# A change to a kernel

A Trainium2 kernel in raw Bass. Each change is traced through the code before it is run; then its result is given, and at the end why.

## The inputs

From the reference program:

~~~python
D_MODEL = 1024
BATCH = 1
SEQ = 512
DEPTH = 1
DEC_BATCH = 1
DEC_SEQ = 32
PAST_LEN = 1024
CHUNK = 64
Q_BLOCK = 128
ML_CHUNK = CHUNK
ML_HEADS = 4
ML_DK = 128
ML_DV = 128
SC_W = 512
CONV_W = 3
DA_HEADS = 4
DA_DQK = 64
DA_DV = 2 * DA_DQK
BR_W = 512
N_BRANCH = 3
D_FF = 2816
EPS = 1e-6
SPLIT_SIZES = (ML_HEADS * ML_DK, ML_HEADS * ML_DK, ML_HEADS * ML_DV, ML_HEADS * ML_DV, ML_HEADS, ML_HEADS,
               SC_W, SC_W, SC_W,
               DA_HEADS * 2 * DA_DQK, DA_HEADS * 2 * DA_DQK, DA_HEADS * DA_DV,
               N_BRANCH * D_MODEL)
IN_WIDTH = sum(SPLIT_SIZES)
kernel_name = "hybrid_mlstm_shortconv_diffattn_stream_step"
_drawn_inputs = setup_inputs
def setup_inputs(seed: int = 0) -> dict:
    key = jax.random.key(seed)
    ks = jax.random.split(key, 24)
    nrm = jax.random.normal
    f = jnp.float32
    return {
        "x_prompt": nrm(ks[0], (BATCH, SEQ, D_MODEL), f),
        "x_sample": nrm(ks[1], (DEC_BATCH, DEC_SEQ, D_MODEL), f),
        "cache_k": nrm(ks[2], (DEPTH, DEC_BATCH, PAST_LEN, DA_HEADS, 2 * DA_DQK), f),
        "cache_v": nrm(ks[3], (DEPTH, DEC_BATCH, PAST_LEN, DA_HEADS, DA_DV), f),
        "state_C": 0.1 * nrm(ks[4], (DEPTH, DEC_BATCH, ML_HEADS, ML_DK, ML_DV), f),
        "state_n": 0.1 * nrm(ks[5], (DEPTH, DEC_BATCH, ML_HEADS, ML_DK), f),
        "state_m": 0.5 * nrm(ks[6], (DEPTH, DEC_BATCH, ML_HEADS), f),
        "state_conv": nrm(ks[7], (DEPTH, DEC_BATCH, CONV_W - 1, SC_W), f),
        "state_ffn": nrm(ks[8], (DEPTH, DEC_BATCH, CONV_W - 1, 2 * D_FF), f),
        "norm1": 1.0 + 0.02 * nrm(ks[9], (DEPTH, D_MODEL), f),
        "w_in": nrm(ks[10], (DEPTH, D_MODEL, IN_WIDTH), f) * D_MODEL ** -0.5,
        "b_if": jnp.stack([0.1 * nrm(ks[11], (DEPTH, ML_HEADS), f),
                           3.0 + 0.1 * nrm(ks[12], (DEPTH, ML_HEADS), f)], axis=1),
        "ml_norm": 1.0 + 0.02 * nrm(ks[13], (DEPTH, ML_HEADS, ML_DV), f),
        "w_sc_conv": nrm(ks[14], (DEPTH, CONV_W, SC_W), f) * CONV_W ** -0.5,
        "da_lambda": 0.1 * nrm(ks[15], (DEPTH, 4, DA_DQK), f),
        "da_norm": 1.0 + 0.02 * nrm(ks[16], (DEPTH, DA_DV), f),
        "w_branch": nrm(ks[17], (DEPTH, N_BRANCH, BR_W, D_MODEL), f) * BR_W ** -0.5,
        "w_out": nrm(ks[18], (DEPTH, D_MODEL, D_MODEL), f) * D_MODEL ** -0.5,
        "norm2": 1.0 + 0.02 * nrm(ks[19], (DEPTH, D_MODEL), f),
        "w_up": nrm(ks[20], (DEPTH, D_MODEL, 2 * D_FF), f) * D_MODEL ** -0.5,
        "w_fconv": nrm(ks[21], (DEPTH, CONV_W, 2 * D_FF), f) * CONV_W ** -0.5,
        "w_down": nrm(ks[22], (DEPTH, D_FF, D_MODEL), f) * D_FF ** -0.5,
        "norm_f": 1.0 + 0.02 * nrm(ks[23], (D_MODEL,), f),
    }
def setup_inputs(seed=0):
    import zlib
    import numpy as np
    out = dict(_drawn_inputs(seed))
    spreads = {}
    factors = {'state_n': 3.988,
     'state_m': 3.271,
     'ml_norm': 8.0,
     'da_norm': 7.165,
     'norm2': 2.753,
     'norm_f': 2.909}
    for name, (base, spread) in spreads.items():
        noise = np.random.default_rng([zlib.crc32(name.encode()), seed]).standard_normal(out[name].shape)
        drawn = base * np.exp(spread * noise) if base else spread * noise
        out[name] = __import__('jax').numpy.asarray(drawn.astype(out[name].dtype))
    for name, factor in factors.items():
        out[name] = (out[name] * factor).astype(out[name].dtype)
    return out
~~~

## The kernel

This version passes the check below. Parts that the changes do not touch are left out, as marked.

~~~python
import concourse.bass as bass
from concourse import mybir
from contextlib import ExitStack
F32 = mybir.dt.float32
F32R = mybir.dt.float32r
ALU = mybir.AluOpType
ACT = mybir.ActivationFunctionType
AX = mybir.AxisListType
P = 128
DM = 1024
KD = DM // P
TP, TS, PAST = 512, 32, 1024
S0 = TP
T = S0 + TS
HALF = T // 2
CUT = HALF - TS
TW = T + 4
TILES = [(0, P), (P, P), (2 * P, P), (3 * P, P), (S0, TS)]
H = 4
BW = 512
DFF = 2816
JF = DFF // P
JU = 2 * JF
EPS = 1e-6
LAM_INIT = 0.2
NEG = -1e30
KQ = 4
UNIT = KQ * P
NRAW, NSPLIT = 4, 5
AHEAD = NSPLIT - 1
W_IN_AT = dict(mq=0, mk=512, mv=1024, mo=1536, sb=2056, sc=2568, sx=3080, dq=3592, dk=4104, dv=4616)
GATES_AT, BRANCH_AT = 2048, 5128
ML_ORDER = (4, 0, 1, 2, 3)
X_ORDER = (4, 0, 1, 2, 3)
A11, A12, A22, S1, S2, S3, S4 = range(7)
LEFT = {1: A11, 2: A12, 3: S4, 4: A22, 5: S1, 6: S2, 7: S3}
T_SLOT = {5: 0, 6: 1, 7: 2, 4: 3}
QUARTER = {1: (0, 0), 2: (1, 0), 3: (1, 1)}
A21 = S4
LEFT_AT = {S1: KD + 1, S2: KD + 2, S3: KD + 3, S4: KD + 4}
def streaming_encoder_step(nc, x_prompt, x_sample, cache_k, cache_v, state_C, state_n, state_m, state_conv,
# ... lines 42 to 45 left out
    ORDER, block_of = [], {}
    def add(kind, *a):
        block_of[(kind, *a)] = len(block_of)
        ORDER.append((kind, a, block_of[(kind, *a)]))
    def unit(kind, *a):
        ORDER.append((kind, a, None))
    def prod(pair, *ws):
        for w in ws:
            add("p", pair, w)
    def tok(pair, i):
        name, jj = pair
        if i < 2:
            add("tok", (name, 2 * jj + i))
        else:
            add("tokS", pair)
# ... lines 61 to 87 left out
    clock, due = [0], []
    def at_time(time, *step):
        due.append((time, len(due), step))
    def tick(amount):
        clock[0] += amount
        for x in sorted(due):
            if x[0] <= clock[0]:
                due.remove(x)
                unit(*x[2])
    at_time(1, "left", 3)
    at_time(2, "rows", 2)
    for u in range(5):
        t0 = 32 + 9 * u
        for dt, sub in ((0, "lw"), (1, "s"), (1, "w"), (2, "qi"), (2, "pt"), (2, "kw"), (4, "n"), (5, "rd"), (6, "sq"),
                        (6, "c"), (6, "rr"), (7, "hn"), (8.9, "h"), (10, "hm")):
            at_time(t0 + dt, "ml", sub, u)
        if ML_ORDER[u] >= 3:
            at_time(t0 + 10, "ml", "out", u)
# ... lines 106 to 116 left out
    def put(pair, w):
        prod(pair, w)
        if w == 3:
            c = clock[0] + 1
            for dt, name, sub in ((1, "mo", "tanh"), (2, "mo", "y"), (3, "mo", "hi"), (3, "mo", "lo"), (1, "gt", "tanh"),
                                  (1, "sx", "u0"), (2, "sx", "w0"), (3, "sx", "u1"), (4, "sx", "w1"),
                                  (4, "sx", "c0"), (6, "sx", "c1"), (1, "sb", "y"), (3, "sb", "hi"), (5, "sb", "lo")):
                if pair[0][:2] == name:
                    at_time(c + dt, "post", pair, sub)
        tick(1)
    def project(pair, i, banks, order):
        br, j = int(pair[0][2]), 2 * pair[1] + i
        assert br < 2 or not [x for x in due if x[2][0] == "at"]
        pr_banks[("pr", br, j)] = (banks, order)
        add("pr", br, j)
        if br == 2:
            at_time(clock[0] + 3, "mg", j)
        tick(2)
# ... lines 135 to 172 left out
    last = pairs[-1]
# ... lines 174 to 198 left out
    def n_of(pair, w):
        return block_of[("p", pair, w)]
    BY_DVE = {"small", "xT", "gtr", "pr", "wo", "up", "dn", "state"}
    drained, count = {}, {"act": 0, "dve": 0}
    merged_at = {q: max(n_of(q, 5), n_of(q, 7)) for q in pairs}
    for kind, a, n in ORDER:
# ... lines 205 to 221 left out
        if kind in ("tok", "tokS") and a[0][0] == "mk":
            early[0] += 1
            return (4 + early[0] % 4,)
        if kind in ("tok", "tokS", "gtr"):
# ... lines 226 to 235 left out
    for kind, a, n in ORDER:
# ... lines 237 to 267 left out
    for kind, a, n in ORDER:
# ... lines 269 to 285 left out
    def u_of(pair, w):
        return first_unit[n_of(pair, w)]
# ... lines 288 to 304 left out
    def tmp_user(key, sem_name, value, row=None, rows=1):
        if row is None:
            row = 2 * pair_turn[0]
            pair_turn[0] ^= 1
        tmp_row[key] = row
        tmp_before[key] = [holder[r] for r in range(row, row + rows) if holder[r]]
        for r in range(row, row + rows):
            holder[r] = (sem_name, value)
    n_y = n_x = 0
    y_no = {}
    for kind, a, n in ORDER:
        if kind in ("wo", "dn"):
# ... lines 317 to 342 left out
    with ctx:
        def sem(name):
            return ctx.enter_context(nc.semaphore(name))
        def up32(n):
            return (n + 31) // 32 * 32
        top = [up32(nc.sbuf_base)]
        def place(name, shape, at=None, dt=F32):
            size = 4
            for n in shape[1:]:
                size *= n
            here = top[0] if at is None else at
            if at is None:
                top[0] += up32(size)
                assert top[0] <= nc.sbuf_top, top[0] - nc.sbuf_top
            return nc.alloc_sbuf_tensor_at(name, shape, dt, offset=here)
        def span(floats):
            at = top[0]
            top[0] += up32(4 * floats)
            return at
        D = ctx.enter_context(nc.psum_tensor("D", [P, 4, 512], F32))
        X = ctx.enter_context(nc.psum_tensor("X", [P, 4, 512], F32))
# ... lines 364 to 366 left out
        T_AT = span(4 * UNIT)
        tw = place("tw", [P, 4, UNIT], T_AT)
        raw_if = place("raw_if", [P, KD, 2 * H])
        A_AT = span(14 * KQ * HALF)
        a_h = place("a_h", [P, 7, KQ, HALF], A_AT, F32R)
        a_l = place("a_l", [P, 7, KQ, HALF], A_AT + 28 * KQ * HALF, F32R)
        a_f = place("a_f", [P, 7, KQ, HALF], A_AT + 28 * KQ * HALF)
        ident_r = place("ident", [P, P], dt=F32R)
        mean_r = place("mean_w", [P, P], dt=F32R)
        causal = place("causal", [P, P], dt=F32R)
        ident, mean_w = ident_r[:].bitcast(F32), mean_r[:].bitcast(F32)
        sel = place("sel", [H, H])
        vec = place("vec", [P, 41])
        hist = place("hist", [P, 2, JU])
        fcw = place("fcw", [P, 3, JU])
        conv_last = place("conv_last", [P, 2, 2, 4])
        b_i, b_f, m_s = place("b_i", [H, 1]), place("b_f", [H, 1]), place("m_s", [H, 1])
        neg_lam = place("neg_lam", [P, 1])
        lam_e = place("lam_e", [P, 2])
        m_half = place("m_half", [P, 1])
# ... lines 387 to 396 left out
        TMP_AT = span(4 * TW)
        tmp = place("tmp", [P, 4, TW], TMP_AT)
        B_AT = top[0]
        def at(offset, name, shape, dt=F32):
            size = 4
            for n in shape[1:]:
                size *= n
            assert B_AT + offset + size <= nc.sbuf_top, (name, B_AT + offset + size - nc.sbuf_top)
            return place(name, shape, B_AT + offset, dt)
# ... lines 406 to 415 left out
        rows_t = at(71840, "rows", [H, 8, T])
        row = {nm: rows_t[:, i, :] for i, nm in enumerate(("lf", "ig", "cum", "m", "u", "g", "inter", "em"))}
        mkT = at(0, "mkT", [P, 4, T])
        mk_tok = at(8704, "mk_tok", [P, 5, H, P])
        mv_tok = at(18944, "mv_tok", [P, 5, H, P + 1])
        f_tmp = at(29280, "f_tmp", [P, 2, T])
        ui = at(33632, "ui", [H, 2, T])
        row["u"], row["inter"] = ui[:, 0, :], ui[:, 1, :]
        C_p = at(40032, "C_p", [P, H, P + 1])
        C_s = at(42112, "C_s", [P, H, P + 1])
        mqT = at(44192, "mqT", [P, 4, T])
        dkT = at(52896, "dkT", [P, 4, T])
        dv_tok = at(61600, "dv_tok", [P, 5, H, P])
        dqT = at(71840, "dqT", [P, 4, T])
# ... lines 430 to 454 left out
        H_AT = A_AT
        h_h = place("h_h", [P, KD, T], H_AT, F32R)
        h_l = place("h_l", [P, KD, T], H_AT + 4 * KD * T, F32R)
        X_AT = H_AT + 8 * KD * T
        xT = place("xT", [P, KD, T], X_AT)
        REST_AT = X_AT + 4 * KD * T
# ... lines 461 to 464 left out
        GG_AT = TMP_AT + 8 * TW
# ... lines 466 to 471 left out
        Y_AT = H_AT + 2 * up32(4 * T)
# ... lines 473 to 478 left out
        x_spill = nc.dram_tensor("x_spill", [P, KD, T], F32).ap()
        sems = {}
        for nm in (
# ... lines 482 to 485 left out
                "sq_x rs_x rs_sum sq_done sq_added norm_mm rs_ready diag_ready rstd_mm rstd_ready "
                "hh_act hl_dve "
                "rows_act rows_dve  "
                "ml_lw ml_scores ml_w ml_qi ml_pt ml_kw ml_num ml_c ml_rd ml_ssq ml_rr ml_hn ml_ht ml_hm "
                "ck_tr ck_dve ck_act "
                "at_s at_mx at_exp at_wd at_tr at_wt at_o at_sq at_rr at_on at_ot at_yc "
                "vec_ready lam_dve lam_act mask_ready "
                "tanh_done y_v y_h y_split yc_split "
                "x_used u_ready cu_ready conv_kept "
                "merged_added merged_v merged_h merged_split "
                "hist_ready acc_ready conv_done th_ready silu_done g_ready gh_ready gl_ready "
                "y_tr y_copied y_dve y_act "
                "cst_ready out_k out_v out_m out_C state_out y_out "
# ... lines 499 to 502 left out
        S = sems
        def wait_drained(eng, n):
            e, v = drained[n]
            eng.wait_ge(S[e + "_drained"], v)
        def wait_pair(eng, pair):
            wait_drained(eng, n_of(pair, 4))
            wait_drained(eng, n_of(pair, 3))
        def wait_tmp_free(eng, key):
            for name, v in tmp_before[key]:
                eng.wait_ge(S[name], v)
        def tmp_of(key):
            return tmp[:, tmp_row[key], 0:T]
        def tmp_pair(key):
            return tmp[:, tmp_row[key]:tmp_row[key] + 2, 0:T]
        def bank(i):
            return (D if i < 4 else X)[:, i % 4, :]
        def banks(n):
            if len(banks_of[n]) == 1:
                return bank(banks_of[n][0])
            lo = banks_of[n][0]
            return (D if lo < 4 else X)[:, lo % 4:lo % 4 + 2, :]
        def dbuf(n):
            return banks(n)[:, :, 0:HALF]
        def chain_bank(pair, w):
            i = pair_banks[pair][{2: 1, 5: 2, 3: 2}.get(w, 0)]
            return bank(i)[:, 0:HALF]
        def dst_of(pair, blk, half):
            name, jj = pair
            cols = slice(HALF * half, HALF * half + HALF)
            full = {"mq": mqT, "dk": dkT, "dq": dqT, "sc": scb}.get(name)
            if full is not None:
                return full[:, 2 * jj + blk, cols]
            if name in ("mv", "dv"):
                return f_tmp[:, blk, cols]
            return tmp[:, tmp_row[pair] + blk, cols]
        def scale_of(pair):
            return 64 ** -0.5 if pair[0] == "dq" else 1.0
        def two(ap):
            return ap.rearrange("p (a b) -> p a b", a=2)
        def gapped(row, dense):
            for cols, wide in ((slice(0, CUT), T), (slice(CUT, HALF), TW)):
                yield two(row[:, 0:wide])[:, :, cols], dense[:, :, cols]
        def src_tok(name, j):
            return {"mk": mkT[:, j, :], "mv": f_tmp[:, j % 2, :], "dk": dkT[:, j, :], "dv": f_tmp[:, j % 2, :]}[name]
        def slot_of(item):
            k = {"dn": (8, 8, 6)[item[2]] if item[0] == "dn" else 0}.get(item[0], KQ)
            width = P if item[0] == "dn" else 2 * P
            return raw[:, ITEMS.index(item) % NRAW, 0:k * width].rearrange("p (k f) -> p k f", k=k)
        def quarter(pair, k, blk):
            return slot_of((pair, k))[:, :, P * blk:P * blk + P]
        def t_view(pair, w):
            return tw[:, T_SLOT[w], :].rearrange("p (k f) -> p k f", k=KQ)
        def whole_view(g):
            what, k0, m, c0 = UNITS[g]
            if what in pair_no:
                return quarter(what, *QUARTER[k0]) if k0 in QUARTER else t_view(what, k0)
            return slot_of(what)[:, k0:k0 + m, c0:c0 + P]
        def split_view(w, g):
            m, f = UNITS[g][2], P if g else 36
            return w[:, g % NSPLIT, 0:m * f].rearrange("p (k f) -> p k f", k=m)
        def wait_item(eng, item):
            i = ITEMS.index(item)
            eng.wait_ge(raw_in[i % NRAW], 16 * (i // NRAW + 1))
        def wait_whole(eng, g):
            what, w = UNITS[g][0:2]
            if g == 0:
                eng.wait_ge(S["if_in"], 16)
            elif what not in pair_no:
                wait_item(eng, what)
            elif w in QUARTER:
                wait_item(eng, (what, QUARTER[w][0]))
            else:
                eng.wait_ge(S["t_ready"], t_no[(what, w)] + 1)
        def wait_split_slot(eng, g):
            if g >= NSPLIT:
                name, v = unit_used[g - NSPLIT]
                eng.wait_ge(S[name], v)
        def wait_item_read(eng, item):
            if item[0] in pair_no:
                q, k = item
                eng.wait_ge(S["wl_ready"], max(u_of(q, w) for w in ((1,), (2, 3))[k]) + 1)
                eng.wait_ge(S["t_ready"], max(t_no[(q, w)] for w in ((5, 6, 7), (4, 7))[k]) + 1)
            else:
                eng.wait_ge(S["wl_ready"], item_last[item] + 1)
        def left_of(x, k):
            return x[:, A11:A21 + 1:A21, k] if k < KQ else x[:, A12:A22 + 1, k - KQ]
        def units(n):
            return range(first_unit[n], first_unit.get(n + 1, len(UNITS)))
# ... lines 591 to 595 left out
            def small(dst, src):
                sp.dma_start(dst, src).then_inc(S["small_in"], 16)
# ... lines 598 to 640 left out
        def _(pool):
            g = nc.gpsimd
            chain = [0]
            def link(ins):
                chain[0] += 1
                ins.then_inc(S["pool_chain"], 1)
                pool.wait_ge(S["pool_chain"], chain[0])
            link(g.memset(ident, 0.0))
            g.affine_select(out=ident_r[:], in_=ident_r[:], compare_op=ALU.not_equal, fill=1.0, base=0,
                            pattern=[[-1, P]], channel_multiplier=1).then_inc(S["const_ready"], 1)
            g.memset(mean_w, 1.0 / DM).then_inc(S["const_ready"], 1)
            link(g.memset(causal[:].bitcast(F32), 0.0))
            g.affine_select(out=causal[:], in_=causal[:], compare_op=ALU.is_ge, fill=NEG, base=0,
                            pattern=[[1, P]], channel_multiplier=-1).then_inc(S["const_ready"], 1)
            g.memset(m_half[:], -0.5).then_inc(S["const_ready"], 1)
            g.memset(ssx[:], 1.0).then_inc(S["const_ready"], 1)
            g.memset(C_p[:], 0.0).then_inc(S["const_ready"], 1)
            link(g.memset(sel[:], 0.0))
            g.affine_select(out=sel[:], in_=sel[:], compare_op=ALU.not_equal, fill=1.0, base=0,
                            pattern=[[-1, H]], channel_multiplier=1).then_inc(S["const_ready"], 1)
            def rstd_small(x, scale, out, done):
                link(g.tensor_scalar(x, x, 1.0 / P, EPS, ALU.mult, ALU.add))
                link(g.tensor_tensor(x, x, m_half[0:x.shape[0], 0:1].to_broadcast(list(x.shape)), ALU.pow))
                g.tensor_tensor(out, x, scale, ALU.mult).then_inc(S[done], 1)
            def low_g(j):
                pool.wait_ge(S["gh_ready"], j + 1)
                g.tensor_tensor(g_l[:, j, :], acc[0][:, j % 2, 0:T], g_h[:, j, :].bitcast(F32), ALU.subtract)\
                    .then_inc(S["gl_ready"], 1)
# ... lines 669 to 671 left out
            for kind, a, n in ORDER:
                if kind == "xT":
                    c, L = a[0], TILES[a[0]][1]
                    pool.wait_ge(S["sq_x"], X_ORDER.index(c) + 1)
                    s = ssx[0:L, c:c + 1]
                    link(g.tensor_scalar(s, s, 1.0 / DM, EPS, ALU.mult, ALU.add))
                    g.tensor_tensor(s, s, m_half[0:L, 0:1], ALU.pow).then_inc(S["rs_x"], 1)
                elif kind in ("wo", "dn") and a[0] < KD - 1:
                    r = {"wo": 1, "dn": 2}[kind]
# ... lines 681 to 691 left out
                elif kind == "ml" and a[0] == "kw":
                    u, c = a[1], ML_ORDER[a[1]]
                    L = TILES[c][1]
                    pool.wait_ge(S["ml_w"], u + 1)
                    if u >= 1:
                        pool.wait_ge(S["ml_num"], u)
                    wait_drained(pool, block_of[("tokS", ("mk", 1))])
                    g.tensor_tensor(kw[0:L], mk_tok[0:L, c], w_ml[0:L, :, L - 1:L].to_broadcast([L, H, P]),
                                    ALU.mult).then_inc(S["ml_kw"], 1)
# ... lines 701 to 721 left out
                elif kind == "gtr":
                    pool.wait_ge(S["rows_dve"], 5)
                    pool.dma_start(p_m[0, 0].unsqueeze(1), row["m"][:, TP - 1:TP],
                                   allow_slow_non_contiguous=True).then_inc(S["out_m"], 16)
                    pool.dma_start(s_m[0, 0].unsqueeze(1), row["m"][:, T - 1:T],
                                   allow_slow_non_contiguous=True).then_inc(S["out_m"], 16)
                elif kind == "post" and a[1] in ("u0", "u1"):
                    j = 2 * a[0][1] + int(a[1][1])
# ... lines 730 to 732 left out
                elif kind == "mg":
                    j = a[0]
                    pool.wait_ge(S["out_v"], 64)
                    pool.wait_ge(S["merged_h"], j + 1)
                    g.tensor_tensor(mg_l[:, j, :], merged[:, j, :], mg_h[:, j, :].bitcast(F32), ALU.subtract).then_inc(S["merged_split"], 1)
                elif kind == "at" and a[0] == "rr":
                    u = a[1]
                    pool.wait_ge(S["at_sq"], u + 1)
                    rstd_small(assq[:, u % 2:u % 2 + 1], rsum[:, u % 4, 0:1], arr[:, u % 2:u % 2 + 1], "at_rr")
                elif kind == "sample" and a == ("ex", 0):
                    pool.wait_ge(S["out_C"], 64)
                    link(g.memset(late_half[:], 0.0))
                    link(g.memset(late_half[0:1, 0:64], NEG))
                    g.memset(late_half[64:65, 0:64], NEG).then_inc(S["mask_ready"], 1)
                    pool.wait_ge(S["mask_ready"], 1)
                elif kind == "at" and a[0] == "yc":
                    u = a[1]
# ... lines 750 to 756 left out
                        yh, yl = (y[:, h, P * i:P * i + P] for y in (yc_h, yc_l))
                    link(g.tensor_copy(yh, src))
                    g.tensor_tensor(yl, src, yh.bitcast(F32), ALU.subtract).then_inc(S["yc_split"], 1)
                elif kind == "left" and a[0] == 3:
                    pool.wait_ge(S["al_ready"], LEFT_AT[S4])
                    g.memset(mv_tok[:, :, :, P:P + 1], 1.0).then_inc(S["const_ready"], 1)
                elif kind == "norm" and a[0]:
                    pool.wait_ge(S["rs_sum"], a[0])
                    g.tensor_tensor(ssx[:], ssx[:], m_half[:].to_broadcast([P, 5]), ALU.pow)\
                        .then_inc(S["rs_ready"], 1)
                elif kind == "up":
                    j, part = a
                    jj = j + JF * part
# ... lines 770 to 790 left out
        def _(act):
            sc = nc.scalar
            chain = [0]
            def link(ins):
                chain[0] += 1
                ins.then_inc(S["act_chain"], 1)
                act.wait_ge(S["act_chain"], chain[0])
            act.dma_start(x_s[0:TS, :], x_sample[0]).then_inc(S["xs_in"], 16)
            act.wait_ge(S["const_ready"], 7)
            sc.activation(kap[:], m_half[:], ACT.Square)
            for i, c in enumerate(X_ORDER):
                L = TILES[c][1]
                act.wait_ge(x_in[c] if c < 4 else S["xs_in"], 16)
                if i >= 1:
                    act.wait_ge(S["sq_x"], i)
                sc.activation(tmp[0:L].rearrange("p a b -> p (a b)")[:, 0:DM],
                              x_t[:, c, :] if c < 4 else x_s[0:TS, :], ACT.Square, accum_out=ssx[0:L, c:c + 1]).then_inc(S["sq_x"], 1)
            def late(dst, src):
                act.dma_start(dst, src, allow_slow_non_contiguous=True).then_inc(S["late_in"], 16)
            late(b_i[:], b_if[0, 0].unsqueeze(1))
            late(b_f[:], b_if[0, 1].unsqueeze(1))
# ... lines 812 to 815 left out
            def split(g):
                wait_whole(act, g)
                wait_split_slot(act, g)
                if g == 0:
                    act.wait_ge(S["gates_zeroed"], 1)
                    for at_col, col in ((0, 0), (32, H)):
                        last = sc.activation(split_view(w_h, 0)[:, :, at_col:at_col + H], raw_if[:, :, col:col + H],
                                             ACT.Copy)
                    last.then_inc(S["wh_ready"], 1)
                else:
                    sc.activation(split_view(w_h, g), whole_view(g), ACT.Copy).then_inc(S["wh_ready"], 1)
            def high_left(q):
                act.wait_ge(S["s_ready"], LEFT_AT[q] - KD)
                sc.activation(a_h[:, q], f_x[:, 0:KQ, 0:HALF] if q == S4 else a_f[:, q], ACT.Copy)\
                    .then_inc(S["ah_ready"], 1)
            def high_g(j):
                act.wait_ge(S["g_ready"], j + 1)
                sc.activation(g_h[:, j, :], acc[0][:, j % 2, 0:T], ACT.Copy).then_inc(S["gh_ready"], 1)
            def square_block(r, j, n):
                wait_drained(act, n)
                wait_tmp_free(act, ("sq", r, j))
                sc.activation(tmp_of(("sq", r, j)), xT[:, j, :], ACT.Square).then_inc(S["sq_done"], 1)
            for kind, a, n in ORDER:
# ... lines 839 to 959 left out
                elif kind == "rows" and a[0] == 0:
                    wait_drained(act, block_of[("if",)])
                    link(sc.activation(row["g"], row["lf"], ACT.Abs))
                    link(sc.activation(row["g"], row["g"], ACT.Exp, scale=-1.0))
                    sc.activation(row["g"], row["g"], ACT.Ln, bias=1.0).then_inc(S["rows_act"], 1)
                elif kind == "rows" and a[0] == 2:
                    act.wait_ge(S["rows_dve"], 6)
                    sc.activation(row["em"], row["m"], ACT.Exp, scale=-1.0)
                    sc.activation(row["inter"][:, 0:P], row["u"][:, 0:P], ACT.Exp)
                    for col, L in TILES[1:4]:
                        sc.activation(row["inter"][:, col:col + L], row["u"][:, col:col + L], ACT.Exp,
                                      bias=row["m"][:, col - 1:col])
                    sc.activation(row["inter"][:, S0:T], row["u"][:, S0:T], ACT.Exp, bias=m_s[:])\
                        .then_inc(S["rows_act"], 2)
                elif kind == "ml" and a[0] in ("w", "sq", "hm"):
                    sub, u = a
                    c = ML_ORDER[u]
                    col, L = TILES[c]
                    if sub == "w":
                        act.wait_ge(S["ml_lw"], u + 1)
                        wait_drained(act, block_of[("gtr", 0)])
                        if u >= 1:
                            act.wait_ge(S["ml_pt"], u)
# ... lines 983 to 1005 left out
                elif kind == "ck":
                    act.wait_ge(S["ck_tr"], a[0] + 1)
                    sc.activation(ckT[:, 2 * a[0] + 1, :].rearrange("p (a b) -> p a b", a=2), X[:, 2:4, :],
                                  ACT.Copy).then_inc(S["ck_act"], 1)
                    if a[0] == 1:
                        act.dma_start(cv[:], cache_v[0, 0].rearrange("(b p) h d -> p b (h d)", p=P))\
# ... lines 1012 to 1077 left out
        def _(dve):
            v = nc.vector
            chain = [0]
            def link(ins):
                chain[0] += 1
                ins.then_inc(S["dve_chain"], 1)
                dve.wait_ge(S["dve_chain"], chain[0])
# ... lines 1085 to 1119 left out
            def low_left(q):
                dve.wait_ge(S["ah_ready"], LEFT_AT[q])
                v.tensor_tensor(a_l[:, q], f_x[:, 0:KQ, 0:HALF] if q == S4 else a_f[:, q], a_h[:, q].bitcast(F32),
                                ALU.subtract).then_inc(S["al_ready"], 1)
            def sum_left(out, x, y, op):
                v.tensor_tensor(out, x, y, op).then_inc(S["s_ready"], 1)
            def combine(u, p0, p1):
                s = psum_p[:, u % 2, :]
                dve.wait_ge(S["at_exp"], u + 2)
                if u == 0:
                    dve.wait_ge(S["lam_dve"], 3)
                link(v.reciprocal(rsum[:, u % 4, :], s))
                link(v.scalar_tensor_tensor(out=kap[:], in0=s[:, 0:1], scalar=rsum[:, u % 4, 1:2], in1=neg_lam[:],
                                            op0=ALU.mult, op1=ALU.mult))
                v.scalar_tensor_tensor(out=p0, in0=p1, scalar=kap[:], in1=p0, op0=ALU.mult, op1=ALU.add)\
                    .then_inc(S["at_wd"], 1)
            for kind, a, n in ORDER:
                B = banks(n) if n is not None and kind != "p" else None
# ... lines 1138 to 1145 left out
                    v.tensor_copy(vec[:], B[:, 0, 0:41]).then_inc(S["vec_ready"], 1)
# ... lines 1147 to 1160 left out
                    v.tensor_tensor(neg_lam[:], neg_lam[:], lam_e[:, 0:1], ALU.subtract).then_inc(S["lam_dve"], 1)
# ... lines 1162 to 1176 left out
                    def low(j):
                        dve.wait_ge(S["ah_ready"], j + 1)
                        v.tensor_tensor(left_of(a_l, j), two(f_x[:, j, :]), left_of(a_h, j).bitcast(F32), ALU.subtract)\
                            .then_inc(S["al_ready"], 1)
# ... lines 1181 to 1210 left out
                elif kind in ("norm", "mean"):
                    r = 2 if kind == "mean" else a[0]
                    M = X[:, 0:2] if r == 1 else dbuf(block_of[("dn", KD - 2)])
# ... lines 1214 to 1250 left out
                elif kind == "rows" and a[0] == 0:
                    wait_drained(dve, block_of[("xT", X_ORDER[-1])])
                    link(v.memset(row["em"], 1.0))
                    for col, _ in TILES:
                        last = v.memset(row["em"][:, col:col + 1], 0.0)
                    last.then_inc(S["rows_dve"], 1)
                elif kind == "rows" and a[0] == 1:
                    dve.wait_ge(S["rows_act"], 1)
                    wait_drained(dve, block_of[("if",)])
                    dve.wait_ge(S["rows_dve"], 1)
                    v.scalar_tensor_tensor(out=row["lf"], in0=row["lf"], scalar=0.0, in1=row["g"], op0=ALU.min,
                                           op1=ALU.subtract).then_inc(S["rows_dve"], 1)
                    dve.wait_ge(S["rows_dve"], 2)
                    v.tensor_tensor_scan(row["cum"], row["em"], row["lf"], 0.0, ALU.mult, ALU.add)
                    v.tensor_tensor_scan(row["m"][:, 0:TP], row["lf"][:, 0:TP], row["ig"][:, 0:TP], 0.0,
                                         ALU.add, ALU.max).then_inc(S["rows_dve"], 2)
                    v.tensor_tensor_scan(row["m"][:, S0:T], row["lf"][:, S0:T], row["ig"][:, S0:T], m_s[:],
                                         ALU.add, ALU.max).then_inc(S["rows_dve"], 1)
                    dve.wait_ge(S["rows_dve"], 5)
                    v.tensor_tensor(row["g"], row["ig"], row["cum"], ALU.subtract)
                    v.tensor_tensor(row["u"], row["cum"], row["m"], ALU.subtract).then_inc(S["rows_dve"], 1)
                elif kind == "gtr":
                    dve.wait_ge(S["dense_done"], n + 1)
                    for t, s in ((gT, 0), (emT, 1)):
                        v.tensor_copy(t[:, 0:4, :], B[:, 32 * s:32 * s + 16].rearrange("p (c h) -> p c h", c=4))
                        last = v.tensor_copy(t[0:TS, 4, :], B[0:TS, 32 * s + 16:32 * s + 20])
                    last.then_inc(S["dve_drained"], 1)
                elif kind == "ml" and a[0] in ("qi", "pt", "rd", "c", "hn"):
# ... lines 1279 to 1281 left out
                    C = C_p if c < 4 else C_s
                    num = X[0:L, 0:2, 0:2 * (P + 1)].rearrange("p a (b e) -> p a b e", b=2)
                    if sub == "qi":
# ... lines 1285 to 1288 left out
                        v.tensor_tensor(qi[:, :, 0:L], mqT[:, :, col:col + L], inter[:, :, 0:L], ALU.mult)
                        v.tensor_copy(il[:], inter[:, :, L - 1]).then_inc(S["ml_qi"], 1)
                    elif sub == "pt":
                        dve.wait_ge(S["ml_w"], u + 1)
# ... lines 1293 to 1453 left out
        def _(pe):
# ... lines 1455 to 1488 left out
                def k_tile(n, g, k, kx):
                    wh, wl = split_view(w_h, g), split_view(w_l, g)
                    for i, (w, x) in enumerate(((wh, a_h), (wh, a_l), (wl, a_h))):
                        for half in range(2):
                            last = t.matmul(banks(n)[0:w.shape[2], half, 0:HALF], w[:, k, :], left_of(x, kx)[:, half, :],
                                            start=kx == 0 and i == 0, stop=kx == KD - 1 and i == 2)
                    return last
# ... lines 1496 to 1509 left out
            def strassen_product(n, q, w):
                g, left = first_unit[n], LEFT[w]
                pe.wait_ge(S["wl_ready"], g + 1)
                if q == pairs[0] and left in LEFT_AT:
                    pe.wait_ge(S["al_ready"], LEFT_AT[left])
                wh, wl, out = split_view(w_h, g), split_view(w_l, g), chain_bank(q, w)
                for k in range(KQ):
                    for i, (wt, x) in enumerate(((wh, a_h), (wh, a_l), (wl, a_h))):
                        last = t.matmul(out, wt[:, k, :], x[:, left, k, :], start=w in (1, 2, 5) and k == i == 0,
                                        stop=k == KQ - 1 and i == 2, skip_group_check=True)
                last.then_inc(S["dense_done"], 1)
            def wait_h():
                def wait(k):
                    if KD - 3 <= k < KD - 1:
                        mean_square(1, k - (KD - 3), X[:, k - (KD - 3), 0:5])
                    pe.wait_ge(S["hl_dve"], k + 1)
                return wait
            def mean_square(r, part, out):
                pe.wait_ge(S[("sq_added", "sq_done")[part]], (KD - 1 + part) * r)
                src = tmp_of(("sq", r, KD - 1)) if part else ssum[r][:]
                for c, (col, L) in enumerate(TILES):
                    last = t.matmul(out[0:L, c:c + 1], src[:, col:col + L], mean_w[:, 0:1], start=True, stop=True)
                last.then_inc(S["norm_mm"], 1)
            def spread_rstd(out, before, tiles):
                for i, c in enumerate(tiles):
                    L = TILES[c][1]
                    pe.wait_ge(S["diag_ready"], before + i + 1)
                    last = t.matmul(out[:, c // 4, P * (c % 4):P * (c % 4) + L], mean_w[0:L, :],
                                    diag[0:L, c, 0:L], start=True, stop=True)
                return last
            def turn_over(times, out=X[:, 3, 2 * P:3 * P]):
                for _ in range(times):
                    t.matmul(out, ident, mean_w, start=True, stop=True)
            pe.wait_ge(S["const_ready"], 2)
            turn_over(6)
            for kind, a, n in ORDER:
                if n is not None:
                    for m in waits_of[n]:
                        wait_drained(pe, m)
                B = banks(n) if n is not None and kind != "p" else None
# ... lines 1550 to 1553 left out
                    t.transpose(B[:, 1, 0:66], small_c[0:66, 0, :], ident[0:66, 0:66])
                    t.transpose(B[:, 1, 66:132], small_c[0:66, 1, :], ident[0:66, 0:66])\
                        .then_inc(S["dense_done"], 1)
                elif kind == "xT":
                    c, L = a[0], TILES[a[0]][1]
                    if c == X_ORDER[0]:
                        pe.wait_ge(S["const_ready"], 7)
                    pe.wait_ge(x_in[c] if c < 4 else S["xs_in"], 16)
                    src = x_t[:, c, :] if c < 4 else x_s[0:TS, :]
                    for j in range(KD):
                        last = t.transpose(B[:, j // 4, P * (j % 4):P * (j % 4) + L], src[:, P * j:P * j + P],
                                           ident[0:L, 0:L])
                    last.then_inc(S["dense_done"], 1)
                    turn_over((0, 0, 2, 3, 0)[X_ORDER.index(c)])
                elif kind == "rstd":
                    turn_over(4)
                    spread_rstd(B, 0, X_ORDER).then_inc(S["dense_done"], 1)
                    for m in waits_of[block_of[("if",)]]:
                        wait_drained(pe, m)
                    turn_over(10, banks(block_of[("if",)])[:, 0, 0:P])
                elif kind == "norm":
                    if a[0] == 2:
                        mean_square(2, 1, banks(block_of[("dn", KD - 2)])[:, 1, 0:5])
                elif kind == "mean":
                    wait_drained(pe, block_of[("dn", KD - 2)])
                    mean_square(2, 0, banks(block_of[("dn", KD - 2)])[:, 0, 0:5])
                elif kind == "mk" and a[0] == 0:
# ... lines 1581 to 1601 left out
                elif kind in ("tok", "tokS"):
                    name, j = a[0]
                    if kind == "tok":
                        if name == "mk":
                            wait_drained(pe, block_of[("mk", j)])
                        else:
                            wait_pair(pe, (name, j // 2))
# ... lines 1609 to 1614 left out
                elif kind == "gtr":
                    pe.wait_ge(S["rows_act"], 2)
                    for s, nm in enumerate(("g", "em")):
                        for c, (col, L) in enumerate(TILES):
                            last = t.transpose(B[0:L, 32 * s + H * c:32 * s + H * c + H], row[nm][:, col:col + L], ident[0:H, 0:H])
                    last.then_inc(S["dense_done"], 1)
                elif kind == "ml" and a[0] in ("lw", "s", "n", "h"):
# ... lines 1622 to 1624 left out
                    C = C_p if c < 4 else C_s
                    hs = range(H)
                    if sub == "lw":
                        if u == 0:
                            wait_pair(pe, ("mq", 1))
                            pe.wait_ge(S["rows_act"], 3)
                            for i in range(4, 8):
                                wait_drained(pe, last_user[i])
                        else:
                            pe.wait_ge(S["ml_c"], u)
                        lw = X[:, 0, :].rearrange("p (h t) -> p h t", h=H)[:, :, 0:L]
                        t.matmul(lw[0:L], ident_r[0:L, 0:L], causal[0:L, 0:L].unsqueeze(1).to_broadcast([L, H, L]),
                                 start=True, stop=False, skip_group_check=True)
                        for h in hs:
                            last = t.matmul(X[0:L, 0, P * h:P * h + L], sel[:, h:h + 1].to_broadcast([H, L]), row["u"][:, col:col + L],
                                     start=False, stop=True, skip_group_check=True)
                        last.then_inc(S["ml_lw"], 1)
                    elif sub == "s":
                        for h in hs:
                            t.matmul(X[:, 2, P * h:P * h + L], sel[:, h:h + 1].to_broadcast([H, P]), row["inter"][:, col:col + L],
                                     start=True, stop=True)
                        for h in hs:
                            last = t.matmul(X[0:L, 1, P * h:P * h + L], mkT[:, h, col:col + L],
                                            mqT[:, h, col:col + L], start=True, stop=True)
                        last.then_inc(S["ml_scores"], 1)
                    elif sub == "n":
                        if u >= 1:
                            pe.wait_ge(S["ml_hm"], u)
                        pe.wait_ge(S["ml_pt"], u + 1)
                        pe.wait_ge(S["ml_qi"], u + 1)
                        pe.wait_ge(S["ml_kw"], u + 1)
                        if u == 0:
                            wait_drained(pe, block_of[("tokS", ("mv", 1))])
                            pe.wait_ge(S["const_ready"], 8)
                        for h in hs:
                            o = X[0:L, h // 2, 129 * (h % 2):129 * (h % 2) + 129]
                            t.matmul(o, qi[:, h, 0:L], C[:, h, :], start=True, stop=False)
                            t.matmul(o, p_ml[0:L, h, 0:L], mv_tok[0:L, c, h, :], start=False, stop=True)
                        for h in hs:
                            last = t.matmul(X[:, 2 + h // 2, 129 * (h % 2):129 * (h % 2) + 129], kw[0:L, h, :],
# ... lines 1665 to 1771 left out
_INS = ["x_prompt", "x_sample", "cache_k", "cache_v", "state_C", "state_n", "state_m", "state_conv", "state_ffn",
        "norm1", "w_in", "b_if", "ml_norm", "w_sc_conv", "da_lambda", "da_norm", "w_branch", "w_out", "norm2",
        "w_up", "w_fconv", "w_down", "norm_f"]
_OUTS = [(1, TP, DM), (1, TS, DM),
# ... lines 1776 to 1779 left out
def kernel(**inputs):
# ... lines 1781 to 1785 left out
    for name in _INS:
        a = _np.ascontiguousarray(inputs[name])
        arrays[f"in_{name}"] = a
        args.append(nc.dram_tensor(f"in_{name}", a.shape, mybir.dt.from_np(a.dtype), kind="ExternalInput").ap())
    for i, shape in enumerate(_OUTS):
        args.append(nc.dram_tensor(f"out_{i}", shape, F32, kind="ExternalOutput").ap())
# ... lines 1792 to 1795 left out
~~~

## The check

Each version is built for the chip and then run in the instruction-level simulator with its race detector on. The run must end, and the outputs must be finite and agree with the reference within bounds. A version can fail by a data race, a semaphore race, a deadlock, NaN or inf, wrong values, a read of memory that it has not written, or a refusal by the build. The simulator fills memory that was never written with NaN and refuses most reads of bytes that still belong to an earlier tile.

## Change 1, to the kernel above

~~~diff
--- before.py
+++ after.py
@@ -96,6 +96,7 @@
                 unit(*x[2])
     at_time(1, "left", 3)
     at_time(2, "rows", 2)
+    at_time(5, "rows", 3)
     for u in range(5):
         t0 = 32 + 9 * u
         for dt, sub in ((0, "lw"), (1, "s"), (1, "w"), (2, "qi"), (2, "pt"), (2, "kw"), (4, "n"), (5, "rd"), (6, "sq"),
@@ -375,7 +376,7 @@
         mean_r = place("mean_w", [P, P], dt=F32R)
         causal = place("causal", [P, P], dt=F32R)
         ident, mean_w = ident_r[:].bitcast(F32), mean_r[:].bitcast(F32)
-        sel = place("sel", [H, H])
+        sel = place("sel", [P, H], dt=F32R)
         vec = place("vec", [P, 41])
         hist = place("hist", [P, 2, JU])
         fcw = place("fcw", [P, 3, JU])
@@ -419,8 +420,11 @@
         mk_tok = at(8704, "mk_tok", [P, 5, H, P])
         mv_tok = at(18944, "mv_tok", [P, 5, H, P + 1])
         f_tmp = at(29280, "f_tmp", [P, 2, T])
-        ui = at(33632, "ui", [H, 2, T])
-        row["u"], row["inter"] = ui[:, 0, :], ui[:, 1, :]
+        ui = at(33632, "ui", [P, 2, T])
+        ui_r = at(33632, "ui_r", [P, 2, T], F32R)
+        rows_r = at(71840, "rows_r", [H, 8, T], F32R)
+        ui_high = rows_r[:, 4:7:2, :]
+        row["u"], row["inter"] = ui[0:H, 0, :], ui[0:H, 1, :]
         C_p = at(40032, "C_p", [P, H, P + 1])
         C_s = at(42112, "C_s", [P, H, P + 1])
         mqT = at(44192, "mqT", [P, 4, T])
@@ -489,7 +493,7 @@
                 "ml_lw ml_scores ml_w ml_qi ml_pt ml_kw ml_num ml_c ml_rd ml_ssq ml_rr ml_hn ml_ht ml_hm "
                 "ck_tr ck_dve ck_act "
                 "at_s at_mx at_exp at_wd at_tr at_wt at_o at_sq at_rr at_on at_ot at_yc "
-                "vec_ready lam_dve lam_act mask_ready "
+                "vec_ready sel_ready ui_zeroed ui_split lam_dve lam_act mask_ready "
                 "tanh_done y_v y_h y_split yc_split "
                 "x_used u_ready cu_ready conv_kept "
                 "merged_added merged_v merged_h merged_split "
@@ -652,12 +656,14 @@
             link(g.memset(causal[:].bitcast(F32), 0.0))
             g.affine_select(out=causal[:], in_=causal[:], compare_op=ALU.is_ge, fill=NEG, base=0,
                             pattern=[[1, P]], channel_multiplier=-1).then_inc(S["const_ready"], 1)
-            g.memset(m_half[:], -0.5).then_inc(S["const_ready"], 1)
             g.memset(ssx[:], 1.0).then_inc(S["const_ready"], 1)
             g.memset(C_p[:], 0.0).then_inc(S["const_ready"], 1)
-            link(g.memset(sel[:], 0.0))
-            g.affine_select(out=sel[:], in_=sel[:], compare_op=ALU.not_equal, fill=1.0, base=0,
-                            pattern=[[-1, H]], channel_multiplier=1).then_inc(S["const_ready"], 1)
+            link(g.memset(sel[:].bitcast(F32), 0.0))
+            for first in (64, 96):
+                g.affine_select(out=sel[first:first + 32, :], in_=sel[first:first + 32, :], compare_op=ALU.not_equal,
+                                fill=1.0, base=0, pattern=[[-1, H]], channel_multiplier=1)                    .then_inc(S["sel_ready"], 1)
+                pool.wait_ge(S["sel_ready"], (first - 32) // 32)
+            g.memset(m_half[:], -0.5).then_inc(S["const_ready"], 1)
             def rstd_small(x, scale, out, done):
                 link(g.tensor_scalar(x, x, 1.0 / P, EPS, ALU.mult, ALU.add))
                 link(g.tensor_tensor(x, x, m_half[0:x.shape[0], 0:1].to_broadcast(list(x.shape)), ALU.pow))
@@ -760,6 +766,9 @@
                 elif kind == "left" and a[0] == 3:
                     pool.wait_ge(S["al_ready"], LEFT_AT[S4])
                     g.memset(mv_tok[:, :, :, P:P + 1], 1.0).then_inc(S["const_ready"], 1)
+                    pool.wait_ge(S["const_ready"], 7)
+                    g.memset(ui[64:P], 0.0).then_inc(S["ui_zeroed"], 1)
+                    pool.wait_ge(S["ui_zeroed"], 1)
                 elif kind == "norm" and a[0]:
                     pool.wait_ge(S["rs_sum"], a[0])
                     g.tensor_tensor(ssx[:], ssx[:], m_half[:].to_broadcast([P, 5]), ALU.pow)\
@@ -796,7 +805,7 @@
                 ins.then_inc(S["act_chain"], 1)
                 act.wait_ge(S["act_chain"], chain[0])
             act.dma_start(x_s[0:TS, :], x_sample[0]).then_inc(S["xs_in"], 16)
-            act.wait_ge(S["const_ready"], 7)
+            act.wait_ge(S["const_ready"], 6)
             sc.activation(kap[:], m_half[:], ACT.Square)
             for i, c in enumerate(X_ORDER):
                 L = TILES[c][1]
@@ -971,6 +980,10 @@
                                       bias=row["m"][:, col - 1:col])
                     sc.activation(row["inter"][:, S0:T], row["u"][:, S0:T], ACT.Exp, bias=m_s[:])\
                         .then_inc(S["rows_act"], 2)
+                    act.wait_ge(S["rows_act"], 3)
+                    act.wait_ge(S["ui_zeroed"], 1)
+                    sc.activation(ui_high, ui[0:H], ACT.Copy).then_inc(S["ui_split"], 1)
+                    sc.activation(ui_r[64:64 + H], ui[0:H], ACT.Copy).then_inc(S["ui_split"], 1)
                 elif kind == "ml" and a[0] in ("w", "sq", "hm"):
                     sub, u = a
                     c = ML_ORDER[u]
@@ -1269,6 +1282,10 @@
                     dve.wait_ge(S["rows_dve"], 5)
                     v.tensor_tensor(row["g"], row["ig"], row["cum"], ALU.subtract)
                     v.tensor_tensor(row["u"], row["cum"], row["m"], ALU.subtract).then_inc(S["rows_dve"], 1)
+                elif kind == "rows" and a[0] == 3:
+                    dve.wait_ge(S["ui_split"], 1)
+                    dve.wait_ge(S["ui_zeroed"], 1)
+                    v.tensor_tensor(ui_r[96:96 + H], ui[0:H], ui_high.bitcast(F32), ALU.subtract).then_inc(S["ui_split"], 1)
                 elif kind == "gtr":
                     dve.wait_ge(S["dense_done"], n + 1)
                     for t, s in ((gT, 0), (emT, 1)):
@@ -1537,10 +1554,11 @@
                     last = t.matmul(out[:, c // 4, P * (c % 4):P * (c % 4) + L], mean_w[0:L, :],
                                     diag[0:L, c, 0:L], start=True, stop=True)
                 return last
-            def turn_over(times, out=X[:, 3, 2 * P:3 * P]):
+            def turn_over(times, out=X[:, 3, :]):
                 for _ in range(times):
-                    t.matmul(out, ident, mean_w, start=True, stop=True)
-            pe.wait_ge(S["const_ready"], 2)
+                    t.matmul(out.rearrange("p (a b) -> p a b", a=4), ident_r[:],
+                             ident_r[:].unsqueeze(1).to_broadcast([P, 4, P]), start=True, stop=True)
+            pe.wait_ge(S["const_ready"], 1)
             turn_over(6)
             for kind, a, n in ORDER:
                 if n is not None:
@@ -1557,20 +1575,20 @@
                 elif kind == "xT":
                     c, L = a[0], TILES[a[0]][1]
                     if c == X_ORDER[0]:
-                        pe.wait_ge(S["const_ready"], 7)
+                        pe.wait_ge(S["const_ready"], 6)
                     pe.wait_ge(x_in[c] if c < 4 else S["xs_in"], 16)
                     src = x_t[:, c, :] if c < 4 else x_s[0:TS, :]
                     for j in range(KD):
                         last = t.transpose(B[:, j // 4, P * (j % 4):P * (j % 4) + L], src[:, P * j:P * j + P],
                                            ident[0:L, 0:L])
                     last.then_inc(S["dense_done"], 1)
-                    turn_over((0, 0, 2, 3, 0)[X_ORDER.index(c)])
+                    turn_over((0, 0, 0, 1, 0)[X_ORDER.index(c)])
                 elif kind == "rstd":
-                    turn_over(4)
+                    turn_over(3)
                     spread_rstd(B, 0, X_ORDER).then_inc(S["dense_done"], 1)
                     for m in waits_of[block_of[("if",)]]:
                         wait_drained(pe, m)
-                    turn_over(10, banks(block_of[("if",)])[:, 0, 0:P])
+                    turn_over(9, banks(block_of[("if",)])[:, 0, :])
                 elif kind == "norm":
                     if a[0] == 2:
                         mean_square(2, 1, banks(block_of[("dn", KD - 2)])[:, 1, 0:5])
@@ -1628,6 +1646,8 @@
                         if u == 0:
                             wait_pair(pe, ("mq", 1))
                             pe.wait_ge(S["rows_act"], 3)
+                            pe.wait_ge(S["ui_split"], 3)
+                            pe.wait_ge(S["sel_ready"], 2)
                             for i in range(4, 8):
                                 wait_drained(pe, last_user[i])
                         else:
@@ -1636,12 +1656,12 @@
                         t.matmul(lw[0:L], ident_r[0:L, 0:L], causal[0:L, 0:L].unsqueeze(1).to_broadcast([L, H, L]),
                                  start=True, stop=False, skip_group_check=True)
                         for h in hs:
-                            last = t.matmul(X[0:L, 0, P * h:P * h + L], sel[:, h:h + 1].to_broadcast([H, L]), row["u"][:, col:col + L],
+                            last = t.matmul(X[0:L, 0, P * h:P * h + L], sel[64:100, h:h + 1].to_broadcast([36, L]), ui_r[64:100, 0, col:col + L],
                                      start=False, stop=True, skip_group_check=True)
                         last.then_inc(S["ml_lw"], 1)
                     elif sub == "s":
                         for h in hs:
-                            t.matmul(X[:, 2, P * h:P * h + L], sel[:, h:h + 1].to_broadcast([H, P]), row["inter"][:, col:col + L],
+                            t.matmul(X[:, 2, P * h:P * h + L], sel[64:100, h:h + 1].to_broadcast([36, P]), ui_r[64:100, 1, col:col + L],
                                      start=True, stop=True)
                         for h in hs:
                             last = t.matmul(X[0:L, 1, P * h:P * h + L], mkT[:, h, col:col + L],
@@ -1655,7 +1675,7 @@
                         pe.wait_ge(S["ml_kw"], u + 1)
                         if u == 0:
                             wait_drained(pe, block_of[("tokS", ("mv", 1))])
-                            pe.wait_ge(S["const_ready"], 8)
+                            pe.wait_ge(S["const_ready"], 7)
                         for h in hs:
                             o = X[0:L, h // 2, 129 * (h % 2):129 * (h % 2) + 129]
                             t.matmul(o, qi[:, h, 0:L], C[:, h, :], start=True, stop=False)
~~~

### Trace

1. The hunks, in order.
   - Schedule: a new unit `("rows", 3)` at time 5.
   - `sel`: from `[H, H]` F32 to `[P, H]` F32R.
   - `ui`: from H to P partitions, with alias `ui_r` (F32R). `rows_r` aliases `rows`, and `ui_high` is its rows 4 and 6.
   - New semaphores `sel_ready`, `ui_zeroed`, `ui_split`.
   - Pool prologue: `m_half` moves last, and `sel` is built at partitions 64 and 96.
   - Pool `left 3`: a memset of `ui[64:P]`.
   - Activation: the wait goes 7 to 6, and there are two copies in `rows 2`.
   - Vector: a subtraction in `rows 3`.
   - `turn_over`: F32R, 512 columns, fewer repeats, first wait 2 to 1.
   - PE: first xT wait 7 to 6, new waits in `lw`, matmuls on partitions 64:100, and the `n` wait 8 to 7.

2. Counts of `const_ready`. New order: ident 1, mean_w 2, causal 3, ssx 4, C_p 5, m_half 6. The `mv_tok` memset makes 7. Activation waits for 6 and then reads `m_half`, which is the sixth. The first xT on PE waits for 6, so mean_w and causal are covered. `n` waits for 7, which is the ones column. The printed waits for 6 and 7 match the removal of the one `sel` increment.

3. Does PE read mean_w after waiting only for 1? The new `turn_over` reads only `ident_r`, whose `affine_select` gives count 1. The `small` transposes read `ident`. `spread_rstd` and `mean_square` come after the xT wait for 6. Closed.

4. Does Pool read `m_half` too early? Its `pow` in the xT branch waits for `sq_x >= 1`. Activation raises that only after `const_ready >= 6`, so the path memset, Activation, Pool orders it. `ssx` (4) is covered the same way.

5. `sel` contents. `link(g.memset(sel[:].bitcast(F32), 0.0))` finishes first. For first=64 the select covers 64..95 and the wait value is 32//32=1; for first=96 it is 64//32=2. With base 0 and channel multiplier 1 counted from the operand's start, ones land at 64+h and 96+h in column h, and 68..95 are zero. Both starts are quadrant starts. `sel_ready >= 2` guards `lw`. Its size stays 16 bytes per partition, padded to 32, so nothing after it moves.

6. `ui` bytes. 2*544*4 = 4352, from 33632 to 37984. `f_tmp` ends at 33632 and `C_p` starts at 40032. The byte range is the old one and only partitions are added. Does the memset strike an earlier tenant on partitions 64..127? The pool waits for `al_ready >= 12`. `low_left(S4)` follows `ah_ready >= 12`, so all reads of `f_x` and `a_f` by the left splits are over. Other tenants of this range, if any, are declared in lines left out. No printed tile overlaps it.

7. `ui_high`. The row order is lf, ig, cum, m, u, g, inter, em, so `4:7:2` picks 4 and 6. Both names were already moved to `ui`, so no row name in use points there. The bytes are 80544..82720 and 84896..87072. `dqT` runs from 71840 to 80544 and misses both. The shape `[4, 2, 544]` equals that of `ui[0:H]`.

8. Writers before readers, on Activation. `rows_dve >= 6` covers u. The last exp raises `rows_act` by 2 to 3, and `act.wait_ge(S["rows_act"], 3)` covers inter. That closes the read-after-write on the same engine, which would otherwise be unsafe. `ui_zeroed >= 1` orders the memset before the copy to `ui_r[64:68]`. One ScalarE operand starting at 0 and the other at 64 is element-aligned, with partitions taken from dim 0.

9. Vector `rows 3`. It waits for `ui_split >= 1` and `ui_zeroed >= 1`. The inputs `ui[0:H]` and `ui_high` both start in quadrant 0, so the differing-quadrant hang described in the Trainium skill's VectorE page does not apply. The output starts at 96 with 4 partitions. Its reads of u and inter are ordered through Activation's first increment.

10. Can `ui_split` be met wrongly? There are three increments in all: two from Activation and one from Vector. The Vector one follows its own wait for 1, so the first to arrive is always the `ui_high` copy. ScalarE's queue is strict FIFO by the skill's PSUM page, and both Activation increments sit on engine instructions. PE waits for 3, the full total, so all three writes are done whichever came last.

11. Does a wait cycle form? `at_time(1, "left", 3)` sorts before `at_time(2, "rows", 2)` and `at_time(5, "rows", 3)`. Activation at `rows 2` needs the Pool memset, which needs `al_ready` 12, which needs `high_left(S4)`. The left calls themselves are in omitted lines, but the pool already needed 12 at `left 3`. Activation raises `rows_act` before it waits for `ui_zeroed`, so PE's `gtr` wait for 2 is not lengthened. Vector's `rows 3` comes after Activation's `rows 2` in ORDER. `lw` for u=0 is at 32. No cycle appears.

12. Values. For column h the stationary picks rows 64+h and 96+h, giving high + low = u (or inter) with both parts F32R. Rows 68..95 hold memset zeros on both operands, so no NaN enters. For u=0, c=4, L=32: stationary `[36, 32]`, moving `[36, 32]`, output `X[0:32, 0, 128h:128h+32]`. For L=128: `[36, 128]` on both sides. The `s` stationary is `[36, 128]`. K = 36 from partition 64 reaches 99, inside the upper half of the array. The bank-0 group still begins with one start=True covering all four heads.

13. Is the F32R typing consistent? `ui_r[64:68]` and `ui_r[96:100]` are written through `ui_r`, and `sel[64:128]` is written by selects in F32R. Only the zeros of rows 68..95 come through the F32 name `ui`. Zero is the same value in either form. Whether a builder check tracks that name is not printed, so a little risk stays.

14. `turn_over` now fills all of `X[:, 3, :]`, 4*128 = 512 columns or one bank, where it once wrote 256:384. Can it strike live data? An xT block writes `P*(j%4)` for j up to 7, so in bank 7 it would already have been hit at column 256; none can be live there. `rstd` issues its dummies before `spread_rstd`, and matmuls complete in program order. Before the `if` block, `waits_of` is drained before the dummies use that whole bank, and the first real matmul has start=True. `small` writes columns 0:132 of its second bank. `banks_for` is left out, so its bank is not known. A live `small` there would already have shared a bank between PE writes and Vector reads.

15. Dummy operands. The stationary is `ident_r` `[P, P]`. The moving operand `[P, 4, P]` has step 0 in a free dimension, as in the `causal` broadcast, and 512 columns is within the limit. The output view is contiguous.

16. Later overwriting of `ui`. Its readers in `lw` and `s` are the same PE instructions as before, at the same places, so printed guards keyed on them still hold. The one new reader, Vector, ends before `ui_split` reaches 3.

17. Weighing. No printed line shows a certain fault. The remaining risks are unseen: the bank of `small`, hidden tenants of the widened range, and the F32 zeros. The riskiest new access is the matmul read of `ui_r[64:100]`, written by three engines. It is closed by `pe.wait_ge(S["ui_split"], 3)` together with the `ui_zeroed` waits before both writers. The forecast is a pass.

Verdict before the run: it passes the check (chance of passing: 75 in 100).

### Result

The version read memory that it had not written, or went out of bounds.

~~~text
RuntimeError: Attempt to read data for sbuf tensor ui_r_102 (id: 59) accessed memory that's potentially conflicting with
  - ui_101 (line 358, 
~~~

## Trying a fix

The message, cut after `line 358`, refuses a read through `ui_r` of bytes that belong to `ui`. Both names start at 33632. The change's `g.memset(ui[64:P], 0.0)` gives partitions 64..127 to `ui`. The Activation copy takes over 64..67 through `ui_r`, and the Vector subtraction takes over 96..99. The matmuls in `lw` and `s` read `ui_r[64:100]`, so 28 of their 36 partitions, 68..95, still belong to `ui`. Step 13 saw the name but weighed only its type. The zeros must be written under the name that PE reads, as `sel` and `causal` already do. A change at the memset serves both reads and keeps F32 zeros. `ui_high` is written and read through `rows_r`, and `ui[0:H]` is written and read through `ui`.

~~~diff
--- before.py
+++ after.py
@@ -768,5 +768,5 @@
                     g.memset(mv_tok[:, :, :, P:P + 1], 1.0).then_inc(S["const_ready"], 1)
                     pool.wait_ge(S["const_ready"], 7)
-                    g.memset(ui[64:P], 0.0).then_inc(S["ui_zeroed"], 1)
+                    g.memset(ui_r[64:P].bitcast(F32), 0.0).then_inc(S["ui_zeroed"], 1)
                     pool.wait_ge(S["ui_zeroed"], 1)
                 elif kind == "norm" and a[0]:
~~~

All 36 partitions that PE reads are now last written through `ui_r`, while `u` and `inter` on partitions 0..3 stay with `ui`. Bytes, zeros, counts and waits are unchanged, so no new race or space fault arises. What remains is a left-out tenant of partitions 64..127 whose data is still live, or a fault after the first `lw` that the refusal hid. Both look less likely than a pass. Chance of passing: 85 in 100.

The patched version passed the check.

The run confirms that writing the zeros through `ui_r` ends the refusal; the patched version was not run on a chip. The memset fills the same bytes with the same zeros in the same order, so the program does what it did before and the patch only quiets the check. It gives up no overlap and no part of the change. The wider `turn_over` and the new `sel` passed only as part of the whole.

## Why change 1 failed

The rule comes from the check's text: most reads of bytes that still belong to an earlier tile are refused. The two runs show that this holds for a second name at the same address, even when the bytes hold the zeros that the reader wants. Before the change, `row["u"]` and `row["inter"]` were written and read through the one name `ui`, and the matmuls read only those H partitions, with no padding between live rows.

On a chip the same zeros would lie at the same addresses, and `ui_zeroed` orders them before the copies that PE waits for through `ui_split`. For this fault only the checker objects. No chip run is shown.

The trace in hindsight. Step 13 went wrong. It located the exact bytes and then answered with "Zero is the same value in either form". It did leave open whether a check tracks the name, but as "a little risk" only. Equal values say nothing about ownership. Step 17 then claimed that `ui_split` and the `ui_zeroed` waits close the access. They close its order, not its ownership.

Step 14 also argues badly. The old `turn_over` wrote only columns 256:384 of its bank and the new one writes 0:512. An earlier tenant in columns 0:132 could have kept its data before and lose it now, so "would already have shared a bank" does not close the question. The patched version keeps the wider writes and passed in the simulator.

Step 16 calls Vector "The one new reader" of `ui`, which is false: the two new Activation copies read `ui[0:H]` as well. They do no harm, because each raises `ui_split` when it completes, and PE waits for 3.

The counts in steps 2, 5 and 10 hold on recount.

To carry over. When a change gives one SBUF range two tensor names, list for every partition of each read the name under which it was last written. Padding zeros between the live rows count too, and a semaphore or an equal value does not satisfy this checker.
